# A change to a kernel

A Trainium2 kernel in raw Bass. Each change is traced through the code before it is run; then its result is given, and at the end why.

## The inputs

From the reference program:

~~~python
D_MODEL = 1024
BATCH = 1
SEQ = 256
DEPTH = 2
N_META = 16
ATT_BLOCK = 128
ATT_HEADS = 16
ATT_HEAD_DIM = 64
DN_HEADS = 8
DN_HEAD_DIM = 128
DN_CONV = 4
DN_CHUNK = 64
FFN_DIM = 2816
FFN_CONV = 3
N_ATTN_LAYERS = (DEPTH + 1) // 2
N_DN_LAYERS = DEPTH // 2
ATT_HD = ATT_HEADS * ATT_HEAD_DIM
DN_HD = DN_HEADS * DN_HEAD_DIM
ATT_IN = 4 * ATT_HD + ATT_HEADS
DN_IN = 4 * DN_HD + 2 * DN_HEADS
EPS = 1e-6
NEG = -1e30
N_A = DEPTH // 2
N_B = DEPTH - N_A
H_A = 16
NOPE_A = 64
ROPE_A = 32
V_A = 64
Q_LORA = 768
KV_LORA = 256
WIDTH_A = H_A * V_A
QBLOCK = 128
H_B = 16
HD_B = 64
WIDTH_B = H_B * HD_B
MOBA_BLOCK = 256
MOBA_TOPK = 3
QCHUNK = 8
THETA = 10000.0
LN_EPS = 1e-5
RMS_EPS = 1e-6
ALPHA = (2 * DEPTH) ** 0.25
BETA = (8 * DEPTH) ** (-0.25)
_drawn_inputs = setup_inputs
def setup_inputs(seed=0):
    out = dict(first_inputs(seed))
    for name, value in second_inputs(seed + 1).items():
        if name != "x":
            out[name + "_2"] = value
    return out
def setup_inputs(seed=0):
    import zlib
    import numpy as np
    out = dict(_drawn_inputs(seed))
    spreads = {}
    factors = {'mla_q_norm_2': 8.0, 'mla_kv_norm_2': 8.0}
    for name, (base, spread) in spreads.items():
        noise = np.random.default_rng([zlib.crc32(name.encode()), seed]).standard_normal(out[name].shape)
        drawn = base * np.exp(spread * noise) if base else spread * noise
        out[name] = __import__('jax').numpy.asarray(drawn.astype(out[name].dtype))
    for name, factor in factors.items():
        out[name] = (out[name] * factor).astype(out[name].dtype)
    return out
~~~

## The kernel

This version passes the check below. Parts that the changes do not touch are left out, as marked.

~~~python
from contextlib import ExitStack
import numpy as np
import concourse.bass as bass
from concourse import mybir
F32 = mybir.dt.float32
F32R = mybir.dt.float32r
ALU = mybir.AluOpType
ACT = mybir.ActivationFunctionType
AX = mybir.AxisListType.X
P = 128
D = 1024
KT = D // P
# ... lines 13 to 18 left out
PAIRS = 8
# ... lines 20 to 22 left out
TP = C * NC
PAD = TP - T
# ... lines 25 to 35 left out
QL, KVL = 6, 2
# ... lines 37 to 117 left out
STREAM = [("w_forget", "s16", 1), ("w_attn", "attn", PAIRS), ("w_attn_out", "out", 2), ("w_up0", "up", FT // 2),
          ("w_down0", "down", KT), ("w_beta_a", "s64", 1), ("w_dn", "attn", DNH), ("w_dn_out", "out", 2),
          ("w_up1", "up", FT // 2), ("w_down1", "row", FT), ("w_latent", "row", KT), ("w_k_rope", "rope", 1),
          ("w_mla_v", "row", KVL), ("w_mla", "mla", PAIRS), ("w_mla_out", "row", KT), ("w_moba_v", "row", KT),
          ("w_moba", "qkg", PAIRS), ("w_moba_out", "row", KT)]
# ... lines 123 to 129 left out
class Steps:
    def __init__(self, eng, sem):
        self.eng, self.sem, self.base, self.n = eng, sem, 0, 0
    def __call__(self, ins):
        ins.then_inc(self.sem, 1)
        self.n += 1
        return self.n
    def settle(self, upto=None):
        self.eng.wait_ge(self.sem, self.base + (self.n if upto is None else upto))
    def loop(self, start, stop, per, body):
        before = self.base + self.n
# ... lines 141 to 145 left out
def wait(eng, sem, value):
    if not isinstance(value, int) or value > 0:
        eng.wait_ge(sem, value)
def build(nc, x, table, params, rows, w, out):
# ... lines 150 to 152 left out
    with ctx:
        def sb(name, shape, rows=P):
            return ctx.enter_context(nc.sbuf_tensor(name, [rows, *shape], F32))
        def sem(name):
            return ctx.enter_context(nc.semaphore(name))
# ... lines 158 to 194 left out
        def pr(name):
            at, n = pcol[name]
            return par[:, at:at + n]
        ident, ones, head_ones = tb("ident"), tb("ones"), tb("head_ones")
        eps = {"rms": tb("rms_eps"), "rms_row": tb("rms_eps_row"), "ln": tb("ln_eps")}
        tokens_in = [sem("tokens_in_0"), sem("tokens_in_1")]
        prime_out = sb("prime_out", [1])
        primed = sem("primed")
        s_in, tables_in, mla_in = sem("s_in"), sem("tables_in"), sem("mla_in")
        early = tcol["rot64"][1]
        loaded = [sem(f"chunk{i}_loaded") for i in range(4)]
        hi_done, lo_done, chunk_used = sem("hi_done"), sem("lo_done"), sem("chunk_used")
        xt_ready, xh_ready, x_ready, ones_ready = sem("xt_ready"), sem("xh_ready"), sem("x_ready"), sem("ones_ready")
        act_step, dve_step, pool_step = sem("act_step"), sem("dve_step"), sem("pool_step")
        sq_ready, sq_used = sem("sq_ready"), sem("sq_used")
        root_done, inverse_done, spread_done = (sem(n) for n in ("root_done", "inverse_done", "spread_done"))
        h_ready, m_ready = sem("h_ready"), sem("m_ready")
        stored = sem("stored")
        tm_done, ht_done, ht_taken = sem("tm_done"), sem("ht_done"), sem("ht_taken")
        ss_done, rb_done, u_done, root_tm = sem("ss_done"), sem("rb_done"), sem("u_done"), sem("root_tm")
        xt_done, xtr_done, xmh_done, xm_ready = (sem(n) for n in ("xt_done", "xtr_done", "xmh_done", "xm_ready"))
        z_done, mv_done, nm_done, res_done, fin_done = (sem(n) for n in ("z_done", "mv_done", "nm_done", "res_done", "fin_done"))
        va_ready, xf_done = sem("va_ready"), sem("xf_done")
        rows_in = {n: sem(f"rows_in_{n}") for n in ROWS[::2]}
        put = Place(0, ARENA)
        q_raw, k_raw = sb("q_raw", [T]), sb("k_raw", [T])
        q_sq, k_sq = sb("q_sq", [T]), sb("k_sq", [T])
        t_sin, th = sb("t_sin", [T]), sb("th", [T])
        q_n, k_n = put("q_n", [T]), put("k_n", [T])
        q_h, k_1 = put("q_h", [2 * SEQ]), put("k_1", [SEQ])
        v_s = put("v_s", [3, P])
        v_f = put("v_f", [T])
        gate, o_tmp = put("gate", [T]), put("o_tmp", [T])
        s_m = put("s_m", [2, 432])
        p_e = put("p_e", [2, 432])
        mx, rs, ri = put("mx", [2, 3]), put("rs", [2, 3]), put("ri", [2, 3])
        pt = put("pt", [2, 384])
        pt0 = put("pt0", [2, T], META)
        sp_a, sp_b, sp_c = (put(n, [T], 64) for n in ("sp_a", "sp_b", "sp_c"))
        rest = put.at
        SC = META + META + P + T
        rows_a = put("rows_a", [2, SC], P, F32R)
        c_2 = put("c_2", [SC])
        put.at = rest
        lat_at = put.at
        lat_op = put("lat_hi", [KT, T], dtype=F32R), put("lat_lo", [KT, T], dtype=F32R)
        kr_raw, kr_cos, kr_sin = (put(n, [SEQ]) for n in ("kr_raw", "kr_cos", "kr_sin"))
        v_tm = put("v_tm", [2, D])
        put.at = lat_at
# ... lines 244 to 250 stand in the diff
        o_ready = sem("o_ready")
        s_done, s_taken, max_ready, exp_done, p_ready = (sem(n) for n in (
            "s_done", "s_taken", "max_ready", "exp_done", "p_ready"))
        pt_done, pt_taken, o_done, o_taken = (sem(n) for n in ("pt_done", "pt_taken", "o_done", "o_taken"))
        small_done, rows_ready, kr_seen, kr_rot, kr_ready = (sem(n) for n in (
            "small_done", "rows_ready", "kr_seen", "kr_rot", "kr_ready"))
        z_known, ln_done = sem("z_known"), sem("ln_done")
        put = Place(0, ARENA)
        hid_op = put("hid_hi", [FT, T], dtype=F32R), put("hid_lo", [FT, T], dtype=F32R)
        g_y, u_y, g_e, hid = (put(n, [2, T]) for n in ("g_y", "u_y", "g_e", "hid"))
        h_tm, y_tm = put("h_tm", [2, D]), put("y_tm", [2, D])
        ss, rb, root_t, rinv = put("ss", [2, 2, 3]), put("rb", [2, 2]), put("root_t", [4, 2, 2]), put("rinv", [4, 2, 2])
        st6, mv, nmr = put("st6", [2, 2, 2, 6]), put("mv", [2, 2, 2]), put("nmr", [2])
        m_flat, h_flat = m[:].rearrange("p k t -> p (k t)"), h[:].rearrange("p k t -> p (k t)")
        junk = sq[:].rearrange("p s t -> p (s t)")[:, 0:HALF_D]
        prod_ready, hid_hi_ready = sem("prod_ready"), sem("hid_hi_ready")
        tap_ready, conv_done, gelu_done, hid_ready = (sem(n) for n in (
            "tap_ready", "conv_done", "gelu_done", "hid_ready"))
        put = Place(0, ARENA)
        rows_d = put("rows_d", [DNH, TP], dtype=F32R)
        put.at = 0
        d_in = put("d_in", [DNH, TP], C)
        d_tr = put("d_tr", [DNH, TP], C)
        put.at -= 4 * DNH * TP
        sel_r = put("sel_r", [HALF, P], dtype=F32R)
        put.at += 4 * (DNH * TP - HALF * P)
        a_tr = put("a_tr", [DNH, TP], C)
        kq_all = put("kq_all", [DNH, 2, TP])
        kn_all, qd_all = kq_all[:, :, 0, :], kq_all[:, :, 1, :]
        kq_psum = banks[0:C, 6:8, :].rearrange("p b t -> p (b t)")[:, 0:NC * 2 * P].rearrange("p (c t) -> p c t", c=NC)
        qk_all = put("qk_all", [DNH, TP], C)
        vb_all = put("vb_all", [DNH, NC, P], C)
        put.at -= 4 * DNH * TP
        v_all = put("v_all", [DNH, TP])
        later_r = put("later_r", [TP], C, F32R)
        ident_r, gc_neg_r = put("ident_r", [C], C, F32R), put("gc_neg_r", [C], P, F32R)
        bg_two = put("bg_two", [TP])
        bg = put("bg", [TP])
        bg_t = put("bg_t", [NC, 64], C)
        eg_t, nbz = put("eg_t", [NC, DNH], C), put("nbz", [NC, DNH], C)
        g_last = put("g_last", [DNH, NC])
        put_o.at = O_AT
        kd_all = put_o("kd_all", [DNH, NC, P], C)
        g_pad = put_o("g_pad", [TP], 64)
        inv_at = put_o.at
        sd_a, sd_b, sd_c = (put_o(n, [T], 64) for n in ("sd_a", "sd_b", "sd_c"))
        put_o.at = inv_at
        inv_r = put_o("inv_r", [2, T], dtype=F32R)
# ... lines 299 to 310 left out
        dn = {n: sem("dn_" + n) for n in (
# ... lines 312 to 326 left out
        def split_hi(act, name, u, q):
# ... lines 328 to 331 left out
            nc.scalar.activation(w_hi[:, at, 0:wd], raw[:, at, 0:wd], ACT.Copy).then_inc(hi_done, 1)
# ... lines 333 to 409 left out
        for n_, (name, tiles) in enumerate(REDUCE):
            sq0[name], red_no[name] = tot, n_
            tot += tiles
        root_no = {n: i + 1 for i, (n, _) in enumerate(REDUCE)}
# ... lines 414 to 450 left out
        def rms_root(act, name, count, cols, dst, where=7, e="rms_row"):
            act.wait_ge(sq_used, sq0[name] + dict(REDUCE)[name])
            n_t = width(cols)
            nc.scalar.activation(dst[:, 0:n_t], bank[where][:, 0:n_t], ACT.Sqrt,
                                 bias=eps[e], scale=float(ROW * ROW) / count).then_inc(root_done, 1)
        def invert_root(dve, name, cols, src, dst):
            dve.wait_ge(root_done, root_no[name])
            nc.vector.reciprocal(dst[:, 0:width(cols)], src[:, 0:width(cols)]).then_inc(inverse_done, 1)
# ... lines 459 to 477 left out
        def x_split_act(act, src, cols, base, ready):
            for j in range(KT):
                act.wait_ge(ready[0], ready[1] + j + 1)
                nc.scalar.activation(x_hi[:, j, cols[0]:cols[1]], src[:, j, cols[0]:cols[1]], ACT.Copy).then_inc(xh_ready, 1)
# ... lines 482 to 518 left out
        def tail_pe(pe):
            g, cols = PAIRS, FULL
# ... lines 521 to 529 left out
            pe_scores(pe, 0, PAIRS - 1)
# ... lines 531 to 534 left out
            pe_transposes(pe, 0, PAIRS - 1)
            part(2, 4, last)
            pe_outputs(pe, 0, PAIRS - 1)
# ... lines 538 to 590 left out
        def out_act(act, wname, norm, cols):
            c0, c1 = cols
            split = out_splits(act, split_hi, wname)
            def tile(j, r):
# ... lines 595 to 601 left out
                nc.scalar.activation(m[:, j, c0:c1], dst[:, c0:c1], ACT.Copy).then_inc(m_ready, 1)
# ... lines 603 to 631 left out
        SCALE = {0: 0.125, 1: 96 ** -0.5, 2: 0.125}
# ... lines 633 to 636 left out
        def s_cols(f):
            at, res = 0, []
            for q0, q1 in blocks(f):
                n = q1 - blocks(f)[0][0]
                res.append((at, at + n))
                at += n
            return res
# ... lines 644 to 648 left out
        def pe_project(pe, f, p):
# ... lines 650 to 653 left out
            if f == 0:
                src = {s: (q, x_op, 0, KT) for q, s in enumerate("qkvg")}
# ... lines 656 to 701 left out
            def turn_values():
                pe.wait_ge(vf_ready, p + 1)
                for b, (b0, b1) in enumerate(blocks(0)):
# ... lines 705 to 707 left out
        def pe_scores(pe, f, p):
# ... lines 709 to 720 left out
            part = list(zip(blocks(f), s_cols(f)))
# ... lines 722 to 724 left out
            for b, ((q0, q1), (s0, s1)) in enumerate(part):
                for hh in range(2):
                    dst, n = bank[5 - hh][:, s0:s1], s1 - s0
# ... lines 728 to 735 left out
        def pe_transposes(pe, f, p):
            g = p + 8 * f
            sc = s_cols(f)
            for hh in range(2):
                pe.wait_ge(p_ready, 2 * g + hh + 1)
# ... lines 741 to 745 left out
                for b, k0, k1, at in lay:
                    mm = nc.tensor.transpose(dst[0:P, at:at + P], p_e[0:P, hh, sc[b][0] + k0:sc[b][0] + k1], ident)
                if f == 0:
                    for b in (1, 2):
                        mm = nc.tensor.transpose(bank[7][0:META, 256 * hh + (b - 1) * P:256 * hh + b * P],
                                                 p_e[0:P, hh, sc[b][0]:sc[b][0] + META], ident)
                    mm = nc.tensor.transpose(dst[0:META, 384:384 + META], p_e[0:META, hh, 0:META], ident[0:META, 0:META])
                mm.then_inc(pt_done, 1)
        def pe_outputs(pe, f, p):
# ... lines 755 to 763 left out
            for i, (r, b, (d0, d1), at) in enumerate(part):
                for hh in range(2):
                    probs = pt0[:, hh, :] if at is None else pt[:, hh, at[0]:at[1]]
                    rows_of = v_s[r, b, 64 * hh:64 * hh + 64] if f == 0 else v_tm[:, b, p * P + 64 * hh:p * P + 64 * hh + 64]
                    mm = nc.tensor.matmul(bank[5][64 * hh:64 * hh + 64, d0:d1], rows_of, probs,
                                          start=i == 0, stop=i == len(part) - 1)
            mm.then_inc(o_done, 1)
        def attention_pe(pe):
# ... lines 772 to 790 left out
            with pe.Fori(2, PAIRS) as p:
                step(p)
        def late_attention_pe(pe, f):
            for p in range(PAIRS):
# ... lines 795 to 821 left out
        def attention_act(act, st, f):
            c0, c1 = span(f)
            n = c1 - c0
            def copy_q(p):
                g = p + 8 * f
                if f == 1:
                    return
                act.wait_ge(chunk_used, projected(f, p, "q"))
                if f == 0:
                    st(nc.scalar.activation(q_raw[:, 0:n], bank[0][:, 0:n], ACT.Copy))
                    nc.scalar.activation(q_sq[:, 0:n], bank[0][:, 0:n], ACT.Square).then_inc(q_copied, 1)
                else:
                    nc.scalar.activation(q_raw[:, 0:n], bank[0][:, 0:n], ACT.Copy).then_inc(q_copied, 1)
            def copy_k(p):
                if f == 1:
                    if not (isinstance(p, int) and p == 0):
                        act.wait_ge(s_done, 2 * (p + 8))
                    act.wait_ge(chunk_used, projected(f, p, "k"))
                    nc.scalar.activation(k_n[0:64, 0:n], bank[1][0:64, 0:n], ACT.Copy)
                    nc.scalar.activation(k_1[64:P, 0:n], bank[1][64:P, 0:n], ACT.Copy).then_inc(k_ready, 1)
                    return
                act.wait_ge(chunk_used, projected(f, p, "k"))
                if f == 0:
                    st(nc.scalar.activation(k_raw[:, 0:n], bank[1][:, 0:n], ACT.Copy))
                    nc.scalar.activation(k_sq[:, 0:n], bank[1][:, 0:n], ACT.Square).then_inc(k_copied, 1)
                else:
                    nc.scalar.activation(k_raw[:, 0:n], bank[1][:, 0:n], ACT.Copy).then_inc(k_copied, 1)
            def roots(p):
                if f == 0:
                    g = p
                    act.wait_ge(q_side, g + 1)
                    wait(act, q_ready, g)
                    nc.scalar.activation(q_sq[:, 0:n], bank[0][:, 0:n], ACT.Sqrt, bias=eps["rms"], scale=1.0 / 64).then_inc(qk_root, 1)
                    act.wait_ge(k_side, g + 1)
                    wait(act, k_ready, g)
                    nc.scalar.activation(k_sq[:, 0:n], bank[1][:, 0:n], ACT.Sqrt, bias=eps["rms"], scale=1.0 / 64).then_inc(qk_root, 1)
            def exps(p):
                g = p + 8 * f
                for hh in range(2):
                    if f == 0:
                        act.wait_ge(max_ready, 2 * g + hh + 1)
                    bl = list(enumerate(zip(blocks(f), s_cols(f))))
                    for b, ((q0, q1), (s0, s1)) in bl:
                        r = slice(0, q1 - q0)
                        if f:
                            act.wait_ge(max_ready, 2 * PAIRS + 4 * (g - PAIRS) + 2 * hh + b + 1)
                        ins = nc.scalar.activation(p_e[r, hh, s0:s1], s_m[r, hh, s0:s1], ACT.Exp, bias=mx[r, hh, b:b + 1],
                                                   scale=-1.0 if f else SCALE[f], accum_out=rs[r, hh, b:b + 1])
                        if b == len(bl) - 1:
# ... lines 871 to 876 stand in the diff
                    act.wait_ge(pt_done, 2 * g + hh + 1)
                    src = (bank[6], bank[4])[hh]
                    if f == 0:
                        nc.scalar.activation(pt0[:, hh, 0:META], src[0:META, 384:384 + META], ACT.Copy)
                        if hh:
                            nc.scalar.activation(pt0[:, :, META:T], bank[7][0:META, :].rearrange("p (h t) -> p h t", h=2),
                                                 ACT.Copy)
                    nc.scalar.activation(pt[:, hh, :], src[:, 0:384], ACT.Copy).then_inc(pt_taken, 1)
            def value_rows(p):
                act.wait_ge(chunk_used, projected(f, p, "v"))
                nc.scalar.activation(v_f[:, 0:n], bank[2][:, 0:n], ACT.Copy).then_inc(vf_ready, 1)
            def value_copy(p):
                act.wait_ge(vt_done, p + 1)
                if not (isinstance(p, int) and p == 0):
                    act.wait_ge(o_done, p)
                nc.scalar.activation(v_s[0:META, 0, :], bank[2][0:META, 0:P], ACT.Copy)
                nc.scalar.activation(v_s[:, 1:3, :], bank[2][:, P:3 * P], ACT.Copy).then_inc(v_ready, 1)
            def gate_tanh(p):
                g = p + 8 * f
                act.wait_ge(chunk_used, projected(f, p, "g"))
                wait(act, gate_ready, g)
                nc.scalar.activation(th[:, 0:n], bank[3][:, 0:n], ACT.Tanh, scale=0.5).then_inc(th_ready, 1)
            def splits(p, qs):
                for q in qs:
                    split_after(act, split_hi, name_of(f), p, q)
            def step(p):
                copy_q(p)
                splits(p, (0,))
                if not (isinstance(p, int) and p == 0):
                    exps(p - 1)
                copy_k(p)
                splits(p, (1,))
                value_rows(p)
                splits(p, (2,))
                roots(p)
                if not (isinstance(p, int) and p == 0):
                    pt_copies(p - 1)
                value_copy(p)
                gate_tanh(p)
                splits(p, (3,))
            def late_step(p):
                copy_q(p)
                splits(p, (0,))
                if p:
# ... lines 921 to 928 stand in the diff
                if p:
                    pt_copies(p - 1)
                gate_tanh(p)
                splits(p, (PER[name_of(f)] - 1,))
            if f == 0:
                step(0)
                step(1)
                st.loop(2, PAIRS - 1, 2 * (len(blocks(f)) - 1) + 2, step)
                step(PAIRS - 1)
                exps(PAIRS - 1)
                pt_copies(PAIRS - 1)
                return
            for p in range(PAIRS):
                late_step(p)
# ... lines 943 to 948 stand in the diff
            prime(act, f"ln{f}")
            tail_split(2)
            tail_split(3)
        def attention_dve(dve, st, f):
            c0, c1 = span(f)
            n = c1 - c0
            sc = s_cols(f)
            mask = tb("mask_a") if f == 0 else tb("mask_b")
            def late_maxima(p):
                g = p + 8 * f
                for hh in range(2):
                    dve.wait_ge(s_done, 2 * g + hh + 1)
                    for b, (s0, s1) in enumerate(sc):
                        nc.vector.tensor_tensor_reduce(s_m[:, hh, s0:s1], bank[5 - hh][:, s0:s1], mask[:, s0:s1], -SCALE[f], 3e38,
                                                       ALU.add, ALU.min, mx[:, hh, b:b + 1]).then_inc(max_ready, 1)
            def maxima(p):
                if f:
                    late_maxima(p)
                    return
                g = p
                if f == 0 and isinstance(p, int) and p == 0:
                    dve.wait_ge(tables_in, 16)
                for hh in range(2):
                    dve.wait_ge(s_done, 2 * g + hh + 1)
                    src = bank[5 - hh]
                    r = slice(0, META)
                    st(nc.vector.tensor_tensor(s_m[r, hh, 0:META], src[r, 0:META], mask[r, 0:META], ALU.add))
                    lo, hi = META, sc[-1][1]
                    nc.vector.tensor_tensor(s_m[:, hh, lo:hi], src[:, lo:hi], mask[:, lo:hi], ALU.add).then_inc(s_taken, 1)
                    dve.wait_ge(s_taken, 2 * g + hh + 1)
                    for b, ((q0, q1), (s0, s1)) in enumerate(zip(blocks(f), sc)):
                        r = slice(0, q1 - q0)
                        st(nc.vector.tensor_reduce(mx[r, hh, b:b + 1], s_m[r, hh, s0:s1], AX, ALU.max, negate=True))
                    st.settle()
                    nc.vector.tensor_scalar(mx[:, hh, :], mx[:, hh, :], SCALE[f], None, ALU.mult).then_inc(max_ready, 1)
            def norm(p, which):
                g = p + 8 * f
                raw, t_, dst, side, ready, bk = {
                    "q": (q_raw, q_sq, q_n, q_side, q_ready, 0), "k": (k_raw, k_sq, k_n, k_side, k_ready, 1)}[which]
                if f == 1:
                    if which == "q":
                        dve.wait_ge(chunk_used, projected(f, p, "q"))
                        if isinstance(p, int) and p == 0:
                            dve.wait_ge(mla_in, 32)
                        nc.vector.tensor_tensor(q_h[:, 0:n], bank[0][:, 0:n], q_sq[:, 0:n], ALU.mult)
                        nc.vector.tensor_tensor(q_h[:, n:2 * n], bank[0][:, n:2 * n], k_sq[:, 0:n], ALU.mult).then_inc(ready, 1)
                    return
                if which == "q":
                    wait(dve, k_ready, g)
                elif f == 0:
                    dve.wait_ge(q_ready, g + 1)
                if f == 0:
                    dve.wait_ge(qk_root, 2 * g + (1 if which == "q" else 2))
                    st(nc.vector.reciprocal(t_sin[:, 0:n], t_[:, 0:n]))
                    st.settle()
                    gain = pr("q_gain" if which == "q" else "k_gain")
                    nc.vector.scalar_tensor_tensor(dst[:, 0:n], raw[:, 0:n], gain, t_sin[:, 0:n], ALU.mult,
                                                   ALU.mult).then_inc(ready, 1)
                    return
                src, rr = bank[bk][:, 0:n], slice(0, P)
                cos, sin = tb("cos64"), tb("sin64")
                dve.wait_ge(side, p + 9)
                st(nc.vector.tensor_tensor(t_sin[rr, 0:n], src, sin, ALU.mult))
                st(nc.vector.tensor_tensor(dst[rr, 0:n], raw[rr, 0:n], cos, ALU.mult))
                st.settle()
                nc.vector.tensor_tensor(dst[rr, 0:n], dst[rr, 0:n], t_sin[rr, 0:n], ALU.add).then_inc(ready, 1)
            def norm_k(p):
                if f == 2:
                    dve.wait_ge(q_ready, p + 17)
                    dve.wait_ge(k_side, p + 9)
                    st(nc.vector.tensor_tensor(t_sin[:, 0:n], bank[1][:, 0:n], tb("sin64"), ALU.mult))
                    st(nc.vector.tensor_tensor(k_n[:, 0:n], k_raw[:, 0:n], tb("cos64"), ALU.mult))
                    st.settle()
                    nc.vector.tensor_tensor(k_n[:, 0:n], k_n[:, 0:n], t_sin[:, 0:n], ALU.add).then_inc(k_ready, 1)
                else:
                    norm(p, "k")
            def bias_rows(p):
                if f == 0:
                    st.settle()
                    for hh in range(2):
# ... lines 1029 to 1036 stand in the diff
                    st(nc.vector.reciprocal(ri[:, hh, 0:n_b], rs[:, hh, 0:n_b]))
                    st.settle()
                    for b, ((q0, q1), (s0, s1)) in enumerate(zip(blocks(f), sc)):
                        r = slice(0, q1 - q0)
                        ins = nc.vector.tensor_scalar(p_e[r, hh, s0:s1], p_e[r, hh, s0:s1], ri[r, hh, b:b + 1], None, ALU.mult)
                        if b == len(sc) - 1:
                            ins.then_inc(p_ready, 1)
            def outputs(p):
                g = p + 8 * f
                dve.wait_ge(o_done, g + 1)
                if f and isinstance(p, int):
                    dve.wait_ge(gate_ready, g + 1)
                wait(dve, o_ready, g)
                st(nc.vector.scalar_tensor_tensor(o_tmp[:, 0:n], bank[5][:, 0:n], 0.5, gate[:, 0:n], ALU.mult, ALU.mult))
                nc.vector.scalar_tensor_tensor(o_hi[:, p, c0:c1], bank[5][:, 0:n], 0.5, gate[:, 0:n],
                                               ALU.mult, ALU.mult).then_inc(o_taken, 1)
            def outputs_lo(p):
                g = p + 8 * f
                dve.wait_ge(o_taken, g + 1)
                nc.vector.tensor_tensor(o_lo[:, p, c0:c1], o_tmp[:, 0:n], o_hi[:, p, c0:c1].bitcast(F32),
                                        ALU.subtract).then_inc(o_ready, 1)
            def gates(p):
                g = p + 8 * f
                dve.wait_ge(th_ready, g + 1)
                wait(dve, o_taken, g)
                if f == 0:
                    nc.vector.tensor_scalar(gate[:, 0:n], th[:, 0:n], 1.0, None, ALU.add).then_inc(gate_ready, 1)
                else:
                    nc.vector.scalar_tensor_tensor(gate[:, 0:n], th[:, 0:n], 1.0, bank[3][:, 0:n], ALU.add,
                                                   ALU.mult).then_inc(gate_ready, 1)
            def splits(p, qs):
                for q in qs:
                    split_after(dve, split_lo, name_of(f), p, q)
            if f == 0:
                z, full = sp_c[0:16], slice(SC - T, SC)
                st(nc.vector.memset(c_2[:], 0.0))
                dve.wait_ge(ln_done, 1)
                dve.wait_ge(z_known, 1)
                st(nc.vector.scalar_tensor_tensor(sp_b[0:16], z, 0.0, sp_a[0:16], ALU.min, ALU.subtract))
                st.settle()
                st(nc.vector.tensor_tensor_scan(z, one_row[0:16, 0:T], sp_b[0:16], 0.0, ALU.mult, ALU.add))
                st.settle()
                st(nc.vector.tensor_scalar(sp_b[0:16], z, -8.0, None, ALU.mult))
                st(nc.vector.tensor_scalar(rows_a[0:16, 0, full], z, -8.0, None, ALU.mult))
                st.settle()
                st(nc.vector.tensor_copy(c_2[0:16, full], rows_a[0:16, 0, full].bitcast(F32)))
                st(nc.vector.tensor_tensor(c_2[32:48, full], sp_b[0:16], rows_a[0:16, 0, full].bitcast(F32), ALU.subtract))
                st.settle()
                st(nc.vector.tensor_copy(c_2[0:64, META:SC - T], c_2[0:64, SC - T:SC - T + META + P]))
                st(nc.vector.tensor_copy(c_2[0:64, 0:META], c_2[0:64, SC - T:SC - T + META]))
            def step(p):
                first = isinstance(p, int) and p == 0
                splits(p, (0,))
                if not first:
                    maxima(p - 1)
                    probs(p - 1)
                splits(p, (1, 2))
                norm(p, "q")
                norm_k(p)
                bias_rows(p)
                if not first:
                    outputs(p - 1)
                    outputs_lo(p - 1)
                gates(p)
                splits(p, (3,))
            def late_step(p):
                if p:
                    maxima(p - 1)
                splits(p, (0,))
                if p:
                    probs(p - 1)
                norm(p, "q")
                if f == 2:
                    norm_k(p)
                splits(p, (1,) if f == 2 else (1, 2))
                if p:
                    outputs(p - 1)
                gates(p)
                splits(p, (PER[name_of(f)] - 1,))
            if f == 0:
                step(0)
                step(1)
                st.loop(2, PAIRS - 1, 1 + 2 + 2 * len(sc) + 2 + 2, step)
                step(PAIRS - 1)
                maxima(PAIRS - 1)
                probs(PAIRS - 1)
                outputs(PAIRS - 1)
                outputs_lo(PAIRS - 1)
                return
            for p in range(PAIRS):
                late_step(p)
# ... lines 1128 to 1135 stand in the diff
            tail_split(2)
            tail_split(3)
        def late_low_pool(pool, f):
            c0, c1 = span(f)
            for p in range(PAIRS - 1):
                pool.wait_ge(o_taken, p + 8 * f + 1)
                nc.gpsimd.tensor_tensor(o_lo[:, p, c0:c1], o_tmp[:, 0:c1 - c0], o_hi[:, p, c0:c1].bitcast(F32),
                                        ALU.subtract).then_inc(o_ready, 1)
        one_row = sb("one_row", [T], 64)
        bg_split = sem("bg_split")
        def ffn_span(f):
            return (0, T) if f == 0 else (META - CONV_PAST, T)
        def two_products(pe, name, dsts, cols, x_base):
            for k in range(KT):
                pe.wait_ge(x_ready, x_base + k + 1)
                for q, dst in enumerate(dsts):
                    if k == 0:
                        weights_here(pe, name, 0, q)
                    mm = product(dst, q, k * P, x_op, k, cols, k == 0, k == KT - 1)
                    if k == KT - 1:
                        mm.then_inc(chunk_used, 1)
        def ffn_pe(pe, f, after_first=None):
            cols = c0, c1 = ffn_span(f)
            name = f"w_up{f}"
            def unit(u, sides=(0, 1)):
                for r in sides:
                    g = u * 2 + (r + FT * f)
                    if not (isinstance(u, int) and u == 0 and f == 0):
                        pe.wait_ge(conv_done, g - 1)
                    for half in range(2):
                        q = 2 * r + half
                        weights_here(pe, name, u, q)
                        for k in range(KT):
                            mm = product(bank[q][:, c0:c1], q, k * P, x_op, k, cols, k == 0, k == KT - 1)
                        mm.then_inc(chunk_used, 1)
            if f:
                pe.wait_ge(conv_done, FT * f)
            two_products(pe, name, (bank[0][:, c0:c1], bank[1][:, c0:c1]), cols, X_BASE[f"pre{2 * f + 1}"])
            unit(0, (1,))
            if after_first:
                after_first()
            with pe.Fori(1, FT // 2) as u:
                unit(u)
        def conv_w(f, j, half, tap):
            cw = pr("ffn_conv").rearrange("p (f j a t) -> p f j a t", f=2, j=FT, a=2)
            return cw[:, f, j, half, tap:tap + 1]
        def ffn_act(act, st, f, after_first=None):
            c0, c1 = ffn_span(f)
            o0 = 0 if f == 0 else META
            def taps(u, r):
                g = u * 2 + (r + FT * f)
                for half, y in ((0, g_y), (1, u_y)):
# ... lines 1188 to 1190 left out
                    nc.scalar.activation(y[:, r, o0:T], bank[2 * r + half][:, o0:T], ACT.Copy,
                                         scale=conv_w(f, u * 2 + r, half, 2)).then_inc(tap_ready, 1)
            def rest(u, r):
# ... lines 1194 to 1199 left out
                nc.scalar.activation(hid_op[0][:, u * 2 + r, o0:T], hid[:, r, o0:T], ACT.Copy).then_inc(hid_hi_ready, 1)
# ... lines 1201 to 1210 left out
        def ffn_dve(dve, st, f):
            o0 = 0 if f == 0 else META
            def step(u, r):
# ... lines 1214 to 1216 left out
                for back in (1, 2):
                    lo = max(o0, back)
                    for half, y in ((0, g_y), (1, u_y)):
                        ins = nc.vector.scalar_tensor_tensor(y[:, r, lo:T], bank[2 * r + half][:, lo - back:T - back],
                                                             conv_w(f, j, half, 2 - back), y[:, r, lo:T], ALU.mult, ALU.add)
                        if back == 1:
                            st(ins)
                        elif half == 1:
                            ins.then_inc(conv_done, 1)
# ... lines 1226 to 1258 left out
        def dn_pe(pe):
# ... lines 1260 to 1378 left out
            for used, b in enumerate((3, 0, 1, 2)):
# ... lines 1380 to 1531 left out
        def dn_act(act, st):
# ... lines 1533 to 1536 left out
            nc.scalar.activation(bg[0:8, PAD:TP], bank[3][0:8, 0:T], ACT.Copy).then_inc(dn["raw"], 1)
            def tap(d, which, dst):
                act.wait_ge(chunk_used, chunk("w_dn", d, which) + 1)
                nc.scalar.activation(dst[:, d, PAD:TP], dn_bank(d, which)[:, 0:T], ACT.Copy,
                                     scale=dn_conv_w(d, which, 3)).then_inc(dn["tap"], 1)
# ... lines 1542 to 1547 left out
            def project(d):
# ... lines 1549 to 1556 left out
                if last:
# ... lines 1558 to 1564 left out
                    nc.scalar.activation(o_gate[:, d, :], bank[3][:, 0:T], ACT.Copy).then_inc(dn["gate"], 1)
# ... lines 1566 to 1578 left out
            def gate_columns():
                act.wait_ge(dn["bgt"], 1)
                nc.scalar.activation(bg_t[:], bank[3][0:C, 0:NC * 64], ACT.Copy).then_inc(dn["bgt_out"], 1)
# ... lines 1582 to 1591 left out
            def exponent():
# ... lines 1593 to 1595 left out
                st(nc.scalar.activation(sd_b[bb], sd_a[bb], ACT.Exp, scale=-1.0))
# ... lines 1597 to 1600 left out
            def fixed_operands():
                for c in range(NC):
                    st(nc.scalar.activation(later_r[:, c * C:(c + 1) * C], tb("later"), ACT.Copy))
                st.settle()
                nc.scalar.activation(ident_r[:], tb("ident_c"), ACT.Copy).then_inc(dn["fixed"], 1)
                nc.scalar.activation(gc_neg_r[:], tb("sum_gc")[:, 0:C], ACT.Copy, scale=-1.0).then_inc(dn["fixed"], 1)
                nc.scalar.activation(bg[0:8, PAD:TP], bg[0:8, PAD:TP], ACT.Sigmoid).then_inc(dn["bg"], 1)
            def value_copy(h):
                act.wait_ge(dn["vt"], h + 1)
                nc.scalar.activation(vb_all[:, h, :, :], bank[6 + h % 2][0:C, 0:NC * P], ACT.Copy).then_inc(dn["vt_out"], 1)
            def decays(h):
# ... lines 1612 to 1620 left out
                st(nc.scalar.activation(g_last[:, h, :], e_row[:, h % 2, :].rearrange("p (c t) -> p c t", c=NC)[:, :, C - 1],
                                        ACT.Copy))
            def key_copies(h):
                act.wait_ge(dn["kt"], h + 1)
                act.wait_ge(dn["dec"], h + 1)
                for c in range(NC):
                    nc.scalar.activation(kd_all[:, h, c, :], bank[2][0:C, c * P:(c + 1) * P], ACT.Copy,
                                         scale=dec[:, h % 2, (c + 1) * C - 1:(c + 1) * C]).then_inc(dn["kt_out"], 1)
# ... lines 1629 to 1641 left out
            nc.scalar.activation(low, bank[3][0:C, 0:NB], ACT.Copy).then_inc(dn["low"], 1)
            last_silus()
            for n in range((LEVELS - 1) * DNH):
# ... lines 1645 to 1648 left out
                nc.scalar.activation(dst, src, ACT.Copy).then_inc(dn["d_in"], 1)
# ... lines 1650 to 1653 left out
            for c in range(NC):
                for hd in range(DNH + (1 if c < NC - 1 else 2)):
                    if hd < DNH:
# ... lines 1657 to 1661 left out
                        nc.scalar.activation(u_st[:, hd % 2, :], bank[2 + hd % 2][0:C, 0:P], ACT.Copy,
                                             scale=bg_t[:, c, hd:hd + 1]).then_inc(dn["u_out"], 1)
                    if 1 <= hd <= DNH:
                        g = c * DNH + hd - 1
                        act.wait_ge(dn["o"], g + 1)
                        nc.scalar.activation(o_raw[:, hd - 1, c * C:(c + 1) * C], bank[4 + (hd - 1) % 2][:, 0:C],
                                             ACT.Copy).then_inc(dn["o_out"], 1)
# ... lines 1669 to 1674 left out
            nc.scalar.activation(root[:, 0:width(TAIL)], bank[6][:, 0:width(TAIL)], ACT.Sqrt, bias=eps["rms"],
                                 scale=1.0 / P).then_inc(dn["oroot"], 1)
            for hd in range(DNH):
                act.wait_ge(dn["onorm"], hd + 1)
                nc.scalar.activation(o_hi[:, hd, TAIL[0]:T], o_gate[:, hd, TAIL[0]:T], ACT.Copy).then_inc(dn["ohi"], 1)
            out_act(act, "w_dn_out", "post2", TAIL)
        def dn_dve(dve, st):
# ... lines 1682 to 1686 left out
            def conv(d, which, y):
                dve.wait_ge(dn["tap"], 3 * d + which + 1)
                for back in (1, 2, 3):
                    ins = nc.vector.scalar_tensor_tensor(y[:, d, PAD + back:TP], dn_bank(d, which)[:, 0:T - back],
                                                         dn_conv_w(d, which, 3 - back), y[:, d, PAD + back:TP], ALU.mult, ALU.add)
                    if back < 3:
                        st(ins)
                        st.settle()
                    else:
                        ins.then_inc(dn["conv"], 1)
# ... lines 1697 to 1708 left out
            def gates():
# ... lines 1710 to 1716 left out
                for c in range(NC):
                    cc = slice(c * C, (c + 1) * C)
                    ins = nc.vector.tensor_tensor_scan(bg[bb, cc], one_row[bb, 0:C], g_pad[bb, cc], 0.0, ALU.mult, ALU.add)
                    st(ins) if c < NC - 1 else ins.then_inc(dn["bg"], 1)
# ... lines 1721 to 1735 left out
            def inverses():
# ... lines 1737 to 1739 left out
                st(nc.vector.reciprocal(rstd[:, 0:n_t], root[:, 0:n_t]))
# ... lines 1741 to 1756 left out
            def prep(h):
# ... lines 1758 to 1760 left out
                for c in range(NC):
                    cc = slice(c * C, (c + 1) * C)
                    ins = nc.vector.scalar_tensor_tensor(a_tr[:, h, cc], kq_psum[:, c, 0:C], bg_t[:, c, h:h + 1], dec[:, h % 2, cc],
                                                         ALU.mult, ALU.mult)
                    st(ins) if c < NC - 1 else ins.then_inc(dn["at"], 1)
# ... lines 1766 to 1861 left out
            nc.vector.reciprocal(rstd[:, 0:n_t], root[:, 0:n_t]).then_inc(dn["oinv"], 1)
# ... lines 1863 to 1932 left out
        def group_tm(pe, stage, t, us, src, dsts, need=None, k0=0, between=()):
# ... lines 1934 to 1939 left out
            for i, (u, n) in enumerate(order):
# ... lines 1941 to 1963 left out
        def turned_hi(act, norm, dst, t, n, at):
            act.wait_ge(xtr_done, 4 * norm + 2 * t + n + 1)
            nc.scalar.activation(dst[0][:, 4 * n:4 * n + 4, tok(t)], by_tile(bank[at]), ACT.Copy).then_inc(xmh_done, 1)
# ... lines 1967 to 1980 left out
        def residual_turn_act(act):
            for t in range(2):
                for n in range(2):
                    act.wait_ge(ht_done, 2 * t + n + 1)
                    nc.scalar.activation(h_tm[:, t, half_n(n)], bank[4 + 2 * t + n], ACT.Copy).then_inc(ht_taken, 1)
# ... lines 1986 to 1999 left out
        def post3_root(act, t):
            act.wait_ge(ss_done, 2 * t + 2)
            act.wait_ge(rb_done, t + 1)
            nc.scalar.activation(root_t[:, POST3, t, 0:1], ss[:, 0, t, 1:2], ACT.Sqrt, bias=rb[:, 0, t:t + 1],
                                 scale=1.0 / D).then_inc(root_tm, 1)
# ... lines 2005 to 2024 left out
        def down_tm_dve(dve, st):
# ... lines 2026 to 2036 left out
            def inverse(t):
                dve.wait_ge(root_tm, t + 1)
                st(nc.vector.reciprocal(rinv[:, POST3, t, 0:1], root_t[:, POST3, t, 0:1]))
# ... lines 2040 to 2100 left out
        def values_taken(act, stage, t, n, at):
            f = (1, 2)[stage == V2]
            tm_wait(act, stage, t, n)
            if f == 2:
                act.wait_ge(o_done, 2 * PAIRS)
            nc.scalar.activation(v_tm[:, t, half_n(n)], bank[at], ACT.Copy).then_inc(va_ready, 1)
        def latent_act(act):
# ... lines 2108 to 2114 left out
            def roots(t):
                act.wait_ge(ss_done, 7 + 3 * t)
                act.wait_ge(rb_done, 3 + t)
                nc.scalar.activation(root_t[:, LATN, t, 0:1], ss[:, 1, t, 1:2], ACT.Sqrt, bias=rb[:, 1, t:t + 1],
                                     scale=1.0 / (QL * P)).then_inc(root_tm, 1)
                nc.scalar.activation(root_t[:, LATN, t, 1:2], ss[:, 1, t, 2:3], ACT.Sqrt, bias=eps["rms"],
                                     scale=1.0 / (KVL * P)).then_inc(root_tm, 1)
# ... lines 2122 to 2138 left out
            nc.scalar.activation(kr_raw[:], bank[0][:, 0:SEQ], ACT.Copy).then_inc(kr_seen, 1)
# ... lines 2140 to 2146 left out
        def latent_dve(dve, st):
# ... lines 2148 to 2158 left out
            def inverses(t):
                dve.wait_ge(root_tm, 4 + 2 * t)
                st(nc.vector.reciprocal(rinv[:, LATN, t, :], root_t[:, LATN, t, :]))
# ... lines 2162 to 2200 left out
        def late_tail_pe(pe, f):
# ... lines 2202 to 2208 left out
            pe_scores(pe, f, PAIRS - 1)
            group(0, [2, 3])
            group(1, [0])
            pe_transposes(pe, f, PAIRS - 1)
            group(1, [1])
            group(1, [2])
            pe_outputs(pe, f, PAIRS - 1)
# ... lines 2216 to 2230 left out
        LN_BANK = ((4, 5), (3, 6))
# ... lines 2232 to 2234 left out
        def ln_act(act):
            def normed(t, n):
                act.wait_ge(nm_done, t + 1)
                act.wait_ge(z_done, 2 * t + n + 1)
                nc.scalar.activation(y_tm[:, t, half_n(n)], y_tm[:, t, half_n(n)], ACT.Identity, bias=nmr[:, t:t + 1],
                                     scale=rinv[:, 2, t, 0:1]).then_inc(xt_done, 1)
            def high(t, n):
                act.wait_ge(xf_done, 2 * t + n + 1)
                nc.scalar.activation(x_hi[:, 4 * n:4 * n + 4, tok(t)], x_f[:, 4 * n:4 * n + 4, P * t:P * (t + 1)],
                                     ACT.Copy).then_inc(xmh_done, 1)
# ... lines 2245 to 2283 left out
        def ln_inverse(dve, st, ln, t):
            dve.wait_ge(root_tm, 6 + 2 * ln + t + 1)
            st(nc.vector.reciprocal(rinv[:, 2 + ln, t, 0:1], root_t[:, 2 + ln, t, 0:1]))
            st.settle()
        def ln_dve(dve, st):
# ... lines 2289 to 2291 left out
            def full(t, n):
                dve.wait_ge(xtr_done, 4 * LN1 + 2 * t + n + 1)
                for i in range(4):
                    k = 4 * n + i
                    ins = nc.vector.tensor_scalar(x_f[:, k, P * t:P * (t + 1)], bank[LN_BANK[t][n]][:, i * P:(i + 1) * P],
                                                  pr("ln_g")[:, k:k + 1], pr("ln_b")[:, k:k + 1], ALU.mult, ALU.add)
                ins.then_inc(xf_done, 1)
# ... lines 2299 to 2404 left out
        def _(act):
            st = Steps(act, act_step)
            def constants_and_first_weight():
                act.wait_ge(s_in, 32)
                nc.scalar.activation(ones_r, ones, ACT.Copy).then_inc(ones_ready, 1)
                nc.scalar.activation(sum_gc_r, tb("sum_gc"), ACT.Copy).then_inc(ones_ready, 1)
# ... lines 2411 to 2420 left out
            st(nc.scalar.activation(sp_b[0:16], sp_a[0:16], ACT.Exp, scale=-1.0))
# ... lines 2422 to 2439 left out
        def _(dve):
            st = Steps(dve, dve_step)
            st(nc.vector.memset(one_row[:], 1.0))
            st(nc.vector.memset(rs[:], 1.0))
# ... lines 2444 to 2470 left out
            st(nc.vector.memset(rs[:], 1.0))
# ... lines 2472 to 2492 left out
def lay_out(inp):
# ... lines 2494 to 2503 left out
    w["w_attn"] = units([[cols(wa, s * D + p * P, P) for s in range(4)] for p in range(PAIRS)])
# ... lines 2505 to 2520 left out
    w["w_mla"] = units([[
# ... lines 2522 to 2525 left out
        cols(wm, D + 32 + p * P, P)] for p in range(PAIRS)])
    w["w_mla_v"] = wide(np.concatenate([ukv[:, i * P + 64:(i + 1) * P] for i in range(2 * PAIRS)], 1))
    w["w_mla_out"] = wide(inp["mla_w_o_2"][0])
    kv, wi = inp["moba_w_kv_2"], inp["moba_w_in_2"][0]
    w["w_moba"] = units([[cols(wi, p * P, P), cols(kv, p * P, P), cols(wi, D + p * P, P)] for p in range(PAIRS)])
# ... lines 2531 to 2584 left out
~~~

## The check

Each version is built for the chip and then run in the instruction-level simulator with its race detector on. The run must end, and the outputs must be finite and agree with the reference within bounds. A version can fail by a data race, a semaphore race, a deadlock, NaN or inf, wrong values, a read of memory that it has not written, or a refusal by the build. The simulator fills memory that was never written with NaN and refuses most reads of bytes that still belong to an earlier tile.

## Change 1, to the kernel above

~~~diff
--- before.py
+++ after.py
@@ -244,7 +244,7 @@
         x_f = put("x_f", [KT, SEQ])
         q_copied, k_copied = sem("q_copied"), sem("k_copied")
         q_side, k_side = sem("q_side"), sem("k_side")
-        qk_root = sem("qk_root")
+        qk_root, sum_inverse = sem("qk_root"), sem("sum_inverse")
         q_ready, k_ready, v_ready, gate_ready, th_ready = (sem(n) for n in (
             "q_ready", "k_ready", "v_ready", "gate_ready", "th_ready"))
         vf_ready, vt_done = sem("vf_ready"), sem("vt_done")
@@ -871,6 +871,13 @@
                             ins.then_inc(exp_done, 1)
                         else:
                             st(ins)
+            def scaled_probs(p):
+                g = p + 8 * f
+                for hh in range(2):
+                    act.wait_ge(sum_inverse, 2 * (g - PAIRS) + hh + 1)
+                    for b, (s0, s1) in enumerate(s_cols(f)):
+                        ins = nc.scalar.activation(p_e[:, hh, s0:s1], p_e[:, hh, s0:s1], ACT.Copy, scale=ri[:, hh, b:b + 1])
+                    ins.then_inc(p_ready, 1)
             def pt_copies(p):
                 g = p + 8 * f
                 for hh in range(2):
@@ -921,8 +928,12 @@
                     exps(p - 1)
                 if f == 2:
                     copy_k(p)
+                    if p:
+                        scaled_probs(p - 1)
                     splits(p, (1,))
                 else:
+                    if p:
+                        scaled_probs(p - 1)
                     splits(p, (1,))
                     copy_k(p)
                     splits(p, (2,))
@@ -943,6 +954,7 @@
             def tail_split(k):
                 split_after(act, split_hi, ("w_mla_out", "w_moba_out")[f - 1], k, 0)
             exps(PAIRS - 1)
+            scaled_probs(PAIRS - 1)
             tail_split(0)
             pt_copies(PAIRS - 1)
             tail_split(1)
@@ -1029,8 +1041,16 @@
                         ins = nc.vector.tensor_scalar(rows_a[:, hh, :], c_2[:], tb("own_head_a")[:, bass.ds(p * 2 + hh, 1)], None,
                                                       ALU.mult)
                     ins.then_inc(rows_ready, 1)
+            def late_probs(p):
+                g = p + 8 * f
+                for hh in range(2):
+                    dve.wait_ge(exp_done, 2 * g + hh + 1)
+                    nc.vector.reciprocal(ri[:, hh, 0:2], rs[:, hh, 0:2]).then_inc(sum_inverse, 1)
             def probs(p):
-                g = p + 8 * f
+                if f:
+                    late_probs(p)
+                    return
+                g = p
                 for hh in range(2):
                     dve.wait_ge(exp_done, 2 * g + hh + 1)
                     n_b = len(sc)
@@ -1128,8 +1148,8 @@
             def tail_split(k):
                 split_after(dve, split_lo, ("w_mla_out", "w_moba_out")[f - 1], k, 0)
             maxima(PAIRS - 1)
+            probs(PAIRS - 1)
             tail_split(0)
-            probs(PAIRS - 1)
             tail_split(1)
             outputs(PAIRS - 1)
             outputs_lo(PAIRS - 1)
~~~

### Trace

1. Hunks in order.
   - H1 adds semaphore `sum_inverse`.
   - H2 adds `scaled_probs` on ACT. It waits on `sum_inverse`, scales `p_e` in place by `ri`, and increments `p_ready` once per head.
   - H3 calls it in ACT `late_step`: after `copy_k(p)` for f=2, and before `splits(p, (1,))` for f=1.
   - H4 calls it in the ACT tail, after `exps(PAIRS - 1)`.
   - H5 splits DVE `probs`. The late part only writes `ri` and increments `sum_inverse`; f=0 keeps its body.
   - H6 moves the DVE tail `probs` ahead of `tail_split(0)`.
   - No PSUM bank changes hands, and no buffer is added.

2. Counts of `sum_inverse`. DVE increments once per head for 8 pairs at f=1 and 8 at f=2. ACT waits `2 * (g - PAIRS) + hh + 1`.
   - f=1, p=0: g=8, waits 1 and 2. p=3: 7 and 8. p=7: 15 and 16.
   - f=2, p=0: g=16, waits 17 and 18. p=7: 31 and 32.
   - There is one incrementing engine, in the same order as the waits, so each value names exactly one reciprocal.

3. Could `p_ready` now be a semaphore race, since DVE raises it for f=0 and ACT for f=1 and f=2? The f=0 body still gives 16, and PE waits up to 16 there. ACT passes its f=0 `pt_copies(PAIRS - 1)`, which waits `pt_done` 16, before any late increment. `pt_done` 16 follows PE's wait for `p_ready` 16. Late ACT increments then start at 17, against PE's wait for 2·8+0+1 = 17. The two increment sets are ordered. `k_ready` is shared likewise: DVE at f=0, ACT in `copy_k` for f=1, DVE at f=2.

4. Reads of `rs` and `ri`. `late_probs` waits `exp_done` 2g+hh+1, which hangs on the last block's Exp. The first block's Exp is older on ACT, whose queue the Trainium skill describes as strict FIFO. The old DVE code read both `rs` columns behind the same wait. `max_ready` counts 4 per pair, so two blocks exist and columns 0:2 cover them. The reciprocal writes all 128 partitions of `ri[:, hh, 0:2]`, and ACT reads columns b=0 and b=1. Every byte is written under that name first, after the arena has been used by other phases.

5. ACT reads `p_e` that its own Exp wrote; queue order alone would not establish that the data is visible. The chain is Exp, `exp_done`, DVE wait, reciprocal, `sum_inverse`, ACT wait. It is a real round trip through semaphores, so the read-after-write is ordered.

6. Overwrites on the next pair.
   - `ri`: the reciprocal for pair p waits for `exp_done` of pair p. ACT issued that Exp after `scaled_probs(p-1)`. Moreover ACT's `pt_copies(p-1)` waits `pt_done`, which follows `p_ready` from those very scalings, before `exps(p)`. The reads have completed.
   - `rs`: ACT writes it again only after the `sum_inverse` wait for the previous pair, so the DVE read is over.
   - `p_e`: Exp for the next pair follows the `pt_done` wait, so PE's transposes have read it.
   - `mx` and `s_m`: DVE rewrites them in the next `late_maxima`, after `late_probs` has waited for both heads' `exp_done`. That wait survived the split.

7. Waits that left with the old late body: the `st.settle()` after the reciprocal. Which later reader leaned on it? `norm` and `norm_k` for f=2 settle themselves. `outputs` writes `o_tmp` with `st`, and its readers wait `o_taken`, carried by the following DVE instruction; the f=0 path reads `o_tmp` under that wait alone. `Steps` counts increments actually issued, so fewer late `st` calls shift nothing. The f=0 `st.loop` count 1+2+2*len(sc)+2+2 matches an unchanged body.

8. Deadlock in the loop, f=1, p=1. ACT runs `splits(1, (0,))`, `exps(0)`, `scaled_probs(0)`. DVE runs `maxima(0)`, low split (1,0), `late_probs(0)`. The low split needs ACT's high split (1,0), which is earlier than the exps; `exps(0)` needs `maxima(0)`. ACT's wait is on an instruction with no dependence on ACT's later `splits(1, (1,))`. p=4 and p=7 repeat this.

9. Deadlock at f=2. `copy_k(p)` stands before `scaled_probs(p-1)`, and waits for the k product of pair p. Could PE hold that product behind `pe_transposes(p-1)`, which needs `p_ready`? The body of `late_attention_pe` is left out, so the order is not printed. What is printed points away from a cycle: ACT takes k before `pt_copies(p-1)`, and PE's tail puts `group(0, [2, 3])` and `group(1, [0])` between scores and transposes. No printed line closes a cycle; this place stays partly open.

10. Deadlock in the tail. ACT: `exps(7)`, `scaled_probs(7)`, `tail_split(0)`, `pt_copies(7)`. Had DVE kept `tail_split(0)` before `probs`, its low split would await ACT's high split, which sits behind `scaled_probs`, which awaits DVE. H6 moves `probs(PAIRS - 1)` directly after `maxima`, so that cycle is absent. PE reaches its transposes after `group(1, [0])`. The two `tail_split(0)` calls come after the scaling on ACT and after `probs` on DVE, so neither gates `p_ready`.

11. Operand legality. `ACT.Copy` with a per-partition `scale` already appears in `key_copies` and in the convolution taps. `p_e` and `ri` are fp32 in SBUF, and in-place activation appears in the Sigmoid on `bg`. The late block is 128 rows, matching the full-partition `late_maxima`. The product exp × 1/sum is unchanged arithmetic; only the engine differs, and the skill gives both engines fp32 compute. One more semaphore looks harmless, though the full count cannot be formed.

12. Weighing. No fault was found on the printed lines. The riskiest new access is ACT's in-place read of `p_e` with `ri`, closed by `act.wait_ge(sum_inverse, 2 * (g - PAIRS) + hh + 1)`. The residual risk is the unprinted PE order in the f=2 loop, which would give a hang if k came after the transposes. The forecast is that the version passes.

Verdict before the run: it passes the check (chance of passing: 87 in 100).

### Result

The version passed the check. It also gave the right result on a Trainium2 chip.

## Why change 1 passed

A near version deadlocked:

~~~text
DeadlockException: Deadlock detected!
simulate(): machine quiescent with 25 timeline(s) still parked — deadlock:
  core 0 I-10017: parked on SemWait { wait: SyncWait { sync_type: semaphore, id: 154, ant_name: Some("sum_inverse"), wait_mode: sem_ge_imm, wait_value: Some(15), wait_reg: None }, receive_overhead_ns: 8 }
  core 0 I-12511: parked on SemWait { wait: SyncWait { sync_type: semaphore, id: 110, ant_name: Some("hi_done"), wait_mode: sem_ge_imm, wait_value: Some(278), wait_reg: None }, receive_overhead_ns: 7 }
[cut]
~~~

From that version to this one:

~~~diff
--- before.py
+++ after.py
@@ -1149,6 +1149,6 @@
                 split_after(dve, split_lo, ("w_mla_out", "w_moba_out")[f - 1], k, 0)
             maxima(PAIRS - 1)
+            probs(PAIRS - 1)
             tail_split(0)
-            probs(PAIRS - 1)
             tail_split(1)
             outputs(PAIRS - 1)
~~~

The place most likely to break was the tail after the last late pair. ACT issues `exps(PAIRS - 1)`, `scaled_probs(PAIRS - 1)`, `tail_split(0)`, and its scaling stands behind `act.wait_ge(sum_inverse, 2 * (g - PAIRS) + hh + 1)`. DVE supplies `sum_inverse` from `late_probs`. The pass depends on DVE calling `probs(PAIRS - 1)` before `tail_split(0)`.

The near version had those two DVE calls the other way round. Its message shows one wait on `sum_inverse` for 15 and another on `hi_done` for 278. With f=1, p=7 and head 0, g is 15 and 2·(15−8)+0+1 = 15, so the first wait is ACT's. The second is likely DVE's low split, since the message names no engine and the bodies of `split_after` and `split_lo` are left out. `split_hi` raises `hi_done` on ACT, and ACT's tail split is queued behind the parked scaling. DVE's reciprocal is in turn queued behind the low split. Each engine waits for an increment that the other has not reached.

The deciding rule comes from the code's order and the message: an engine's wait must not need an increment queued behind a wait on its own later instruction. In the kernel before the change, DVE did the scaling itself and ACT's `tail_split(0)` waited for no reciprocal, so the old order was safe.

The trace in hindsight. The forecast was right. Step 10 decided it: it described the cycle between DVE's low split and ACT's `scaled_probs`, and named the moved `probs(PAIRS - 1)` as what removes it. The near run's two printed waits, on `sum_inverse` and `hi_done`, fit that cycle, though the step named neither semaphore. The count in step 2, 15 for p=7 and head 0 at f=1, equals the message's value.



Step 10 relied on the low split waiting for the high one, a line left out; the `hi_done` wait in the message supports it. Step 9 left the PE order at f=2 open, and its appeal to the tail says little about the loop. The simulator pass settles that doubt for the check, and the chip run gave the right result.

To carry over. When work moves from one engine to another and adds a wait back to the first, list both queues around each later handshake between them, in the tail after the loop as well, and check that neither engine waits for something queued behind a wait of the other that needs the waiting engine's own later instruction.
